# A change to a kernel

A Trainium2 kernel in raw Bass. Each change is traced through the code before it is run; then its result is given, and at the end why.

## The inputs

From the reference program:

~~~python
D_MODEL = 1024
BATCH = 1
SEQ = 128
DEPTH = 2
DEC_BATCH = 1
DEC_SEQ = 256
PAST_LEN = 128
GRID_W = 64
N_MIXERS = 2
N_RWKV_LAYERS = (DEPTH + 1) // 2
N_NA_LAYERS = DEPTH // 2
HEAD_DIM = 64
N_HEADS = D_MODEL // HEAD_DIM
DECAY_LORA = 64
ICLR_LORA = 64
GATE_LORA = 128
WIN_ROWS = 8
WIN_COLS = 16
N_GROUPS = 4
EXPERTS_PER_GROUP = 4
N_EXPERTS = N_GROUPS * EXPERTS_PER_GROUP
TOP_K_IN_GROUP = 2
D_EXPERT = 256
N_MOD = 6
NORM_EPS = 1e-6
GN_EPS = 64e-5
ATTN_BLOCK = 128
kernel_name = 'bidir_rwkv7_natten_hmoe_step'
~~~

The reference program's inputs, by name, type and shape:

~~~text
x_prompt: float32 [1, 128, 1024]
x_sample: float32 [1, 256, 1024]
c: float32 [1, 1024]
state_rwkv: float32 [1, 1, 2, 16, 64, 64]
cache_na_k: float32 [1, 1, 128, 16, 64]
cache_na_v: float32 [1, 1, 128, 16, 64]
c_ctx: float32 [1024]
norm_mix: float32 [2, 1024]
norm_ffn: float32 [2, 1024]
ada_w: float32 [2, 1024, 6144]
ada_b: float32 [2, 6144]
rwkv_mu: float32 [1, 6, 1024]
rwkv_w_r: float32 [1, 1024, 1024]
rwkv_w_k: float32 [1, 1024, 1024]
rwkv_w_v: float32 [1, 1024, 1024]
rwkv_w_o: float32 [1, 1024, 1024]
rwkv_w0: float32 [1, 2, 1024]
rwkv_w1: float32 [1, 2, 1024, 64]
rwkv_w2: float32 [1, 2, 64, 1024]
rwkv_a0: float32 [1, 2, 1024]
rwkv_a1: float32 [1, 2, 1024, 64]
rwkv_a2: float32 [1, 2, 64, 1024]
rwkv_g1: float32 [1, 1024, 128]
rwkv_g2: float32 [1, 128, 1024]
rwkv_k_k: float32 [1, 1024]
rwkv_k_a: float32 [1, 1024]
rwkv_r_k: float32 [1, 16, 64]
rwkv_lnx_g: float32 [1, 1024]
rwkv_lnx_b: float32 [1, 1024]
na_w_qkv: float32 [1, 1024, 3072]
na_w_o: float32 [1, 1024, 1024]
na_rpb: float32 [1, 16, 15, 31]
moe_w_grp: float32 [2, 1024, 4]
moe_b_grp: float32 [2, 4]
moe_w_exp: float32 [2, 1024, 16]
moe_b_exp: float32 [2, 16]
moe_w1: float32 [2, 16, 1024, 256]
moe_w3: float32 [2, 16, 1024, 256]
moe_w2: float32 [2, 16, 256, 1024]
final_norm: float32 [1024]
~~~

## The kernel

This version passes the check below. Parts that the changes do not touch are left out, as marked.

~~~python
from contextlib import ExitStack
import numpy as np
import concourse.bass as bass
from concourse import mybir
F32 = mybir.dt.float32
BF16 = mybir.dt.bfloat16
I32 = mybir.dt.int32
ALU = mybir.AluOpType
ACT = mybir.ActivationFunctionType
AX = mybir.AxisListType
P = 128
D = 1024
DC = D // P
CTX, LAT = 128, 256
T = CTX + LAT
NT = T // P
H, HD = 16, 64
NS = 6
PIECE = 2048
NE, DE = 16, 256
# ... lines 21 to 32 left out
GRID, ROWS = 64, LAT // 64
# ... lines 34 to 59 left out
    earlier = s[:, None] < s[None, :]
# ... lines 61 to 102 left out
        self.ident = sb("ident", [P, P])
# ... lines 104 to 112 left out
        self.s0t = sb("s0t", [P, 2, DC, HD])
# ... lines 114 to 126 left out
        self.psum = ctx.enter_context(nc.psum_tensor("psum", [P, 8, 512], F32))
# ... lines 128 to 136 left out
    def sem(self, name):
        self.phase_sems.append(self.nc.alloc_semaphore(name=name))
        return self.phase_sems[-1]
# ... lines 140 to 195 left out
    slot, before = n % NS, n - NS
# ... lines 197 to 199 left out
        sem, value = k.used[before]
# ... lines 201 to 218 left out
def phase_inputs(k):
    nc, a = k.nc, k.a
    consts_in, vec_in, x_in = k.sem("consts_in"), k.sem("vec_in"), k.sem("x_in")
    vec_t, vec_ok, x_t, x_half = k.sem("vec_t"), k.sem("vec_ok"), k.sem("x_t"), k.sem("x_half")
    sig_c = k.sem("sig_c")
    rows = [k.ws[0:n, 128 * i:128 * i + 128] for i, n in enumerate((128, 48, 96))]
# ... lines 225 to 231 left out
    def _(block):
        @block.sync
        def _(sp):
            sp.dma_start(k.ident[:], a["c_ident"]).then_inc(consts_in, 16)
# ... lines 236 to 242 left out
        def _(act):
# ... lines 244 to 254 left out
            nc.scalar.copy(x3[:, 4:8, :], k.psum[:, 4:8, 0:T]).then_inc(x_half, 1)
# ... lines 256 to 262 left out
        def _(pe):
# ... lines 264 to 271 left out
            pe.wait_ge(x_in, 32)
# ... lines 273 to 296 left out
class Norm:
# ... lines 298 to 307 left out
        at = self.SQ
# ... lines 309 to 342 left out
    def broadcast(self, pe):
        pe.wait_ge(self.inverted, 1)
        for n in range(NT):
            last = self.k.nc.tensor.matmul(self.rstd[:, P * n:P * n + P], self.inverse[:, n:n + 1].to_broadcast([P, P]), self.k.ident[:],
# ... lines 347 to 353 left out
        at = self.mod_at + DC
        self.k.nc.vector.scalar_tensor_tensor(self.gs, self.k.mod[:, at:at + DC, :], 1.0,
                                              self.gain.unsqueeze(2).to_broadcast([P, DC, 2]), ALU.add, ALU.mult).then_inc(self.gained, 1)
    def shift_act(self, act, part):
        act.wait_ge(self.gained, 1)
        for c in part:
            act.wait_ge(self.scaled, c + 1)
            for s, (t0, t1) in enumerate(((0, CTX), (CTX, T))):
                self.k.nc.scalar.activation(self.h[:, c, t0:t1], self.tmp[:, c, t0:t1], ACT.Identity,
                                            bias=self.k.mod[:, self.mod_at + c, s:s + 1], scale=self.gs[:, c, s:s + 1]).then_inc(self.moved, 1)
    def shift_on(self, eng, ops, part):
        eng.wait_ge(self.gained, 1)
        for c in part:
            eng.wait_ge(self.scaled, c + 1)
            for s, (t0, t1) in enumerate(((0, CTX), (CTX, T))):
                ops.tensor_scalar(self.h[:, c, t0:t1], self.tmp[:, c, t0:t1], self.gs[:, c, s:s + 1],
# ... lines 370 to 375 left out
def phase_ada(k):
# ... lines 377 to 380 left out
    rows = k.ws[:, 0:512]
# ... lines 382 to 385 left out
    def _(block):
        @block.tensor
        def _(pe):
# ... lines 389 to 405 left out
            for t in range(4):
                last = nc.tensor.transpose(k.psum[:, 1, P * t:P * t + P], rows[:, P * t:P * t + P], k.ident[:])
# ... lines 408 to 412 left out
        def _(act):
# ... lines 414 to 418 left out
            nc.scalar.copy(rows, k.psum[:, 0, :]).then_inc(copied, 1)
# ... lines 420 to 439 left out
def phase_rwkv_project(k):
    nc = k.nc
    first = k.taken
# ... lines 443 to 449 stand in the diff
    FREE = [0, 0, 0, 8, 9, 11]
# ... lines 451 to 453 left out
    zeros, zero_ok, zero_out = k.slab[:, S_NKK, 0:512], k.sem("zero_ok"), k.sem("zero_out")
# ... lines 455 to 475 stand in the diff
        @block.tensor
# ... lines 477 to 525 left out
        def _(sp):
# ... lines 527 to 530 left out
            for i, name in enumerate(("rwkv_w2", "rwkv_a2")):
                sp.dma_start(k.slab[:, S_Y, D * i:D * i + D], k.a[name][0].rearrange("d r n -> (d r) n")).then_inc(lora_in, 16)
# ... lines 533 to 539 stand in the diff
            nc.gpsimd.tensor_copy(k.level[:].rearrange("p d l t -> p (d l t)"), masks[:, 4 * P:4 * P + 2 * len(LEVELS) * HD]).then_inc(masks_ok, 1)
            nc.gpsimd.tensor_copy(k.lower[:], masks[0:64, 4 * P + 2 * len(LEVELS) * HD:]).then_inc(masks_ok, 1)
        @block.scalar
        def _(act):
# ... lines 544 to 550 left out
            act.dma_start(masks[:, 4 * P:4 * P + 2 * len(LEVELS) * HD], k.a["c_level"]).then_inc(masks_in, 16)
            act.dma_start(masks[:, 4 * P + 2 * len(LEVELS) * HD:], k.a["c_lower"]).then_inc(masks_in, 16)
# ... lines 553 to 555 left out
            for d in range(2):
                act.dma_start(k.ws[0:HD, STATE[d]:STATE[d] + D].rearrange("i (h j) -> i h j", h=H),
# ... lines 558 to 567 left out
            for c in range(DC):
                act.wait_ge(proj, c + 1)
                nc.scalar.copy(r3[:, c, :], bank(c)[:, 0:T]).then_inc(read_out, 1)
# ... lines 571 to 575 left out
            nc.scalar.copy(t2, bank(DC + 1)[:, 0:T]).then_inc(read_out, 1)
# ... lines 577 to 580 left out
            for c in range(DC):
                act.wait_ge(proj, o + 1)
                nc.scalar.copy(k3[:, c, :], bank(o)[:, 0:T]).then_inc(read_out, 1)
                o += 1
            for j in range(4):
                for n in range(NT):
                    act.wait_ge(proj, o + 1)
                    nc.scalar.copy(v3[:, n, 256 * j:256 * j + 256], bank(o)[:, 0:256]).then_inc(read_out, 1)
# ... lines 589 to 592 left out
STATE = (2048, 6912)
ADA = [(0, j) for j in range(4, 12)] + [(1, j) for j in range(12)]
ADA_SLOTS = (5, 0, 1, 2)
def load_ada(k, eng, i):
    n, half = divmod(i, 2)
    layer, j = ADA[n]
    src = k.a["ada_w"][layer].rearrange("(c p) n -> p c n", p=P)[:, 4 * half:4 * half + 4, 512 * j:512 * j + 512]
    eng.dma_start(k.ring[:, ADA_SLOTS[i % 4], :].rearrange("p (c n) -> p c n", c=4), src).then_inc(k.ada_in[i % 4], 16)
def phase_scan(k):
# ... lines 602 to 604 left out
    def pair(name):
        return [k.sem(f"scan_{name}{d}") for d in range(2)]
    exp_ar, exp_kb, exp_rest, staged, rate_ok, first_ok, tmp_ok, rest_ok = (pair(n) for n in ("exp_ar", "exp_kb", "exp_rest", "staged", "rate_ok", "first_ok", "tmp_ok", "rest_ok"))
    a_done, a_ok, t_done, t_ok, x_done, x_ok, xt_done, xt_ok = (
        pair(n) for n in ("a_done", "a_ok", "t_done", "t_ok", "x_done", "x_ok", "xt_done", "xt_ok"))
    r_done, r_ok, u_done, u_ok, y_done, y_ok = (pair(n) for n in ("r_done", "r_ok", "u_done", "u_ok", "y_done", "y_ok"))
    half_done, half_ok, late_done, u_all = (pair(n) for n in ("half_done", "half_ok", "late_done", "u_all"))
    khat_ok, kt_done, kt_ok, s_done, s_copied, s_out, s_step, s_ok = (
        pair(n) for n in ("khat_ok", "kt_done", "kt_ok", "s_done", "s_copied", "s_out", "s_step", "s_ok"))
    band_done, band_ok, band_out, x_in = (pair(n) for n in ("band_done", "band_ok", "band_out", "x_in"))
    small_in, solved, z_ok, z_out = (k.sem("scan_" + n) for n in ("small_in", "solved", "z_ok", "z_out"))
    LV = len(LEVELS)
    TILE = [(0, 0), (1, 2), (2, 1)]
    SPREAD = [(c, e) for c in range(2) for e in range(2)]
    def at(step, q, per, local):
        return q * per + (4 * per * step + local)
    ROUNDS = [(step, q) for step in range(3) for q in range(4)]
    LAST = ROUNDS[-1]
    def place(r, d):
        return ROUNDS[r][1], TILE[ROUNDS[r][0]][d], r % 2
    ada_mul, ada_ok, sel_done, sel_ok, mod_ok = (k.sem("scan_" + n) for n in ("ada_mul", "ada_ok", "sel_done", "sel_ok", "mod_ok"))
    MOD_PAIRS = len(ADA) // 2
    z_done, z_read, scanned, mid_ok, centred = (pair(n) for n in ("z_done", "z_read", "scanned", "mid_ok", "centred"))
# ... lines 628 to 633 stand in the diff
    rate_in = [k.ws[:, RATES_T + T * i:RATES_T + T * i + T] for i in range(2)]
    lora = k.slab[:, S_Y, 0:2 * D]
# ... lines 636 to 638 left out
    state = [k.ws[0:HD, at:at + D] for at in STATE]
# ... lines 640 to 643 left out
    def norms_of(v, b):
        return v[:, 6 * BATCH[b][0]:6 * BATCH[b][1]]
    class Dir:
        def __init__(self, d):
            w = k.ws[:, WORDS * d:WORDS * (d + 1)]
            lent = k.ring[:, 3 + d, :]
            self.ars, self.kbs = [], []
            for x in (w, lent):
                self.ars.append(x[:, 0:512].rearrange("p (c g t) -> p c g t", c=2, g=2))
                self.kbs.append(x[:, 512:1024].rearrange("p (g c t) -> p g c t", g=2, c=2))
# ... lines 654 to 666 left out
            self.band = lent[:, 1280:1536].rearrange("p (u n) -> p u n", u=4)
# ... lines 668 to 674 left out
            self.late = slice(64, 128) if d == 0 else slice(0, 64)
            self.early = slice(0, 64) if d == 0 else slice(64, 128)
            spots = k.a["bands"][d].rearrange("(u n) -> u n", u=4)
# ... lines 678 to 682 left out
    D2 = [Dir(0), Dir(1)]
# ... lines 684 to 687 left out
    band_blocks = (k.a["bands"].rearrange("d (b n) -> (d b) n", n=1040)[:, 0:1024]
                   .rearrange("b (i n) -> b i n", i=16)[:, :, 0:16])
    @k.block()
    def _(block):
        @block.tensor
# ... lines 693 to 698 stand in the diff
                    last.then_inc(xt_done[d], 1)
            def pairs(b, odd, g, done):
                for c in range(2):
                    for e in range(2):
                        rows = slice(64 * e, 64 * e + 64)
                        out = k.psum[:, b.bank + 2 * (1 - g) + e, 256 * c:256 * c + 256]
# ... lines 705 to 727 stand in the diff
                    for half in range(2):
                        i = 2 * n + half
                        pe.wait_ge(k.ada_in[i % 4], 16 * (i // 4 + 1))
                        w = k.ring[:, ADA_SLOTS[i % 4], :].rearrange("p (c n) -> p c n", c=4)
                        for c in range(4):
                            last = nc.tensor.matmul(k.psum[32 * c:32 * c + 32, 2, :], k.silu_c[:, 4 * half + c, to_rows], w[:, c, :],
                                                    start=i % 4 == 0, stop=i % 4 == 3)
                        last.then_inc(ada_mul, 1)
            def select(m):
                pe.wait_ge(ada_ok, m + 1)
# ... lines 738 to 741 left out
            def rates_in(lo, hi):
                for i in range(lo, hi):
# ... lines 744 to 747 left out
                    for d in range(2):
                        rows = slice(HD * d, HD * d + HD)
                        nc.tensor.matmul(z_bank(d, i), lora[rows, D * kind + c * P:D * kind + c * P + P], rate_in[kind][rows, :],
                                         start=True, stop=True).then_inc(z_done[d], 1)
            def sum_squares(lo, hi):
                for c in range(lo, hi):
# ... lines 754 to 758 left out
            def casts(lo, hi):
                for c in range(lo, hi):
                    if c >= 2:
                        pe.wait_ge(nkk_ok, c - 1)
                    for n in range(NT):
                        for e in range(2):
                            at = 6 * c + 2 * n + e
                            last = nc.tensor.matmul(k.psum[HD * e:HD * e + HD, (1, 5)[c % 2], P * n:P * n + P],
                                                    inverse[:, at:at + 1].to_broadcast([P, HD]), k.ident[:], start=True, stop=True)
# ... lines 768 to 770 left out
            rates_in(2, 6)
            pe.wait_ge(kk_floored, 1)
# ... lines 773 to 785 stand in the diff
            rates_in(12, 14)
            casts(4, 6)
            rates_in(14, 16)
            casts(6, DC)
# ... lines 790 to 801 stand in the diff
                r = 4 * step + q
                for d, b in enumerate(D2):
                    pe.wait_ge(rest_ok[d], 2 * r + 2)
                    pe.wait_ge(y_ok[d], 2 * r + 2)
                    if 1 <= r <= 4:
# ... lines 807 to 819 stand in the diff
                        if i == 0:
                            pe.wait_ge(x_in[d], 32 * r + 32)
                            pe.wait_ge(a_ok[d], 4 * r + 2)
# ... lines 823 to 828 left out
                    for d, b in enumerate(D2):
                        pe.wait_ge(t_ok[d], LV * r + i + 1)
                        if i:
                            pe.wait_ge(xt_ok[d], LV * r + i)
                        for u in range(4):
# ... lines 834 to 842 stand in the diff
                        pe.wait_ge(khat_ok[d], 2 * r + 2)
                        for g in range(2):
                            for c in range(2):
                                last = nc.tensor.transpose(k.psum[:, b.bank + 3, P * (2 * g + c):P * (2 * g + c) + P],
                                                           b.kbs[odd][:, g, c, :], k.ident[:])
# ... lines 848 to 851 left out
                if step:
                    for d, b in enumerate(D2):
                        for c, e in SPREAD:
                            rows = slice(64 * e, 64 * e + 64)
                            nc.tensor.matmul(k.psum[:, b.bank + e, 64 * c:64 * c + 64], b.ars[odd][rows, c, 0, :], b.s0[rows, c, :],
# ... lines 857 to 868 left out
                def y_values(d):
# ... lines 870 to 872 left out
                    for c, e in SPREAD:
                        rows = slice(64 * e, 64 * e + 64)
                        nc.tensor.matmul(k.psum[rows, b.bank + 3 * e, P * c:P * c + P], b.v[:, c, e, :], b.ak[:, e, c, 1, :],
                                         start=c == 0, stop=False)
                def y_state(d):
                    b = D2[d]
                    for c, e in SPREAD:
                        rows = slice(64 * e, 64 * e + 64)
                        nc.tensor.matmul(k.psum[rows, b.bank + 3 * e, P * c:P * c + P], b.s0[rows, c, :], b.ars[odd][rows, c, 1, :],
# ... lines 882 to 904 left out
                for d, b in enumerate(D2):
                    pe.wait_ge(u_all[d], r + 1)
                    if step < 2:
                        for source in range(2):
                            for c, e in SPREAD:
                                out = k.psum[64 * e:64 * e + 64, b.bank + 1, 64 * c:64 * c + 64]
                                key = b.kt[:, source, c, 64 * e:64 * e + 64]
                                val = (b.v[:, c, e, :], b.u[:, 2 * e + c, :])[source]
# ... lines 913 to 918 stand in the diff
                        out = k.psum[rows, b.bank + 3 * e, P * c:P * c + P]
# ... lines 920 to 928 stand in the diff
            def exps(d, q, n, odd, which):
                b = D2[d]
                inc, exc = (b.p[:, bass.ds(2 * q, 2), bass.ds(n, 1), lo:lo + P].squeeze(2) for lo in (1, 0))
                ar, kb = b.ars[odd], b.kbs[odd]
                ins = (exc, inc, inc) if d == 0 else (inc, exc, exc)
                for i in which:
                    dst, sign = ((ar[:, :, 0, :], -1), (ar[:, :, 1, :], -1), (kb[:, 0, :, :], 1))[i]
# ... lines 936 to 944 stand in the diff
            def mod_copy(m):
                layer, j = ADA[2 * m]
                act.wait_ge(sel_done, m + 1)
                nc.scalar.copy(k.mod[:, 48 * layer + 4 * j:48 * layer + 4 * j + 8, :].rearrange("p (b t) s -> p b t s", b=2),
                               k.psum[:, 2, 0:16].rearrange("p (t b s) -> p b t s", t=4, b=2)).then_inc(sel_ok, 1)
            def sigmoids(lo, hi):
                for i in range(lo, hi):
# ... lines 952 to 965 left out
            for d in range(2):
                act.wait_ge(centred[d], 1)
                exps(d, *place(0, d), (0, 2))
            for d in range(2):
                exps(d, *place(0, d), (1,))
            sigmoids(4, 5)
            band_copy(0)
            sigmoids(5, 10)
# ... lines 974 to 986 stand in the diff
                r = 4 * step + q
                if (step, q) != LAST:
                    for d in range(2):
                        if r:
                            act.wait_ge(y_done[d], r)
                        exps(d, *place(r + 1, d), (1,))
# ... lines 993 to 996 left out
                for i, l in enumerate(LEVELS):
                    for d, b in enumerate(D2):
                        act.wait_ge(xt_done[d], LV * r + i + 1)
                        nc.scalar.copy(b.halves(b.xt, l)[:, :, :, 1 - d, :],
                                       b.halves(k.psum[:, b.bank + 2, :].rearrange("p (u t) -> p u t", u=4), l)[:, :, :, 1 - d, :]).then_inc(xt_ok[d], 1)
                if step < 2:
                    for d, b in enumerate(D2):
                        act.wait_ge(kt_done[d], r + 1)
                        nc.scalar.copy(b.kt.rearrange("p g c f -> p (g c f)"), k.psum[:, b.bank + 3, :]).then_inc(kt_ok[d], 1)
                for d, b in enumerate(D2):
                    act.wait_ge(r_done[d], r + 1)
                    nc.scalar.copy(b.r.rearrange("p (e c) n -> p e (c n)", e=2), k.psum[:, b.bank:b.bank + 2, 0:P]).then_inc(r_ok[d], 1)
                    if r + 2 < len(ROUNDS):
                        exps(d, *place(r + 2, d), (0,))
                for d, b in enumerate(D2):
                    act.wait_ge(u_done[d], r + 1)
                    nc.scalar.copy(b.u.rearrange("p u n -> p (u n)"), k.psum[:, b.bank + 2, 0:256]).then_inc(u_ok[d], 1)
                    if r + 2 < len(ROUNDS):
                        exps(d, *place(r + 2, d), (2,))
                if step == 0:
                    for d, b in enumerate(D2):
# ... lines 1018 to 1020 left out
                        nc.scalar.copy(b.s_ctx.rearrange("p c n -> p (c n)"), k.psum[:, b.bank + 1, 0:P]).then_inc(s_copied[d], 1)
                if r + 2 < len(ROUNDS):
                    band_copy(r + 2)
        @block.vector
        def _(dve):
            def scaled_ar(d, r):
                q, n, odd = place(r, d)
                ar = D2[d].ars[odd]
                nkk = k.act3(S_NKK)[:, bass.ds(2 * q, 2), bass.ds(P * n, P)]
                dve.wait_ge(exp_ar[d], r + 1)
                nc.vector.tensor_tensor(ar[:, :, 0, :], ar[:, :, 0, :], nkk, ALU.mult).then_inc(first_ok[d], 1)
            def scaled_kb(d, r):
                b = D2[d]
                kb = b.kbs[r % 2]
                dve.wait_ge(exp_kb[d], r + 1)
                dve.wait_ge(rate_ok[d], r + 1)
                nc.vector.scalar_tensor_tensor(kb[:, 1, :, :], b.rate, -1.0, kb[:, 0, :, :], ALU.mult, ALU.mult).then_inc(first_ok[d], 1)
            def scaled_rest(d, q, n, odd, r):
                b = D2[d]
                ar, kb = b.ars[odd], b.kbs[odd]
                toks = bass.ds(P * n, P)
                res, key = (k.act3(i)[:, bass.ds(2 * q, 2), toks] for i in (S_R, S_K))
                dve.wait_ge(exp_rest[d], r + 1)
                nc.vector.tensor_tensor(ar[:, :, 1, :], ar[:, :, 1, :], res, ALU.mult).then_inc(rest_ok[d], 1)
                for c in range(2):
                    nc.vector.tensor_scalar(b.tmp[:, c, :], b.a[:, bass.ds(2 * q + c, 1), toks].squeeze(1),
# ... lines 1047 to 1051 left out
                dve.wait_ge(first_ok[d], 2 * r + 2)
                nc.vector.tensor_tensor(kb[:, 0, :, :], kb[:, 0, :, :], b.tmp, ALU.mult).then_inc(rest_ok[d], 1)
            def masked(r, d, i):
                b = D2[d]
                dve.wait_ge(a_done[d], 2 * r + i + 1)
                src = k.psum[:, b.bank + 2 * i:b.bank + 2 * i + 2, :].rearrange("p e (c g t) -> p (e c) g t", c=2, g=2)
                dst = (b.ab, b.ak)[i].rearrange("p e c g t -> p (e c) g t")
                for part, cols in ((slice(0, P), b.late), (b.early, b.early)):
                    mask = k.causal[part, d, :, cols].unsqueeze(1).to_broadcast([part.stop - part.start, 4, 2, 64])
                    nc.vector.tensor_tensor(dst[part, :, :, cols], src[part, :, :, cols], mask, ALU.mult).then_inc(a_ok[d], 1)
            def scans(lo, hi):
                for c in range(lo, hi):
                    for d in range(2):
# ... lines 1065 to 1077 stand in the diff
            def floor(b):
                dve.wait_ge(kk_summed, BATCH[b][1])
                nc.vector.tensor_scalar(norms_of(norm2, b), norms_of(sums, b), 1e-24, None, ALU.max).then_inc(kk_floored, 1)
# ... lines 1081 to 1088 stand in the diff
            for b in D2:
                nc.vector.memset(b.p[:, :, :, 0:1], 0.0).then_inc(edge_zero, 1)
            for c in range(*BATCH[0]):
                nc.vector.tensor_scalar(kk[:, c, :], k3[:, c, :], k.vec[:, V_KK + c:V_KK + c + 1], None, ALU.mult).then_inc(kk_scaled, 1)
            dve.wait_ge(edge_zero, 2)
            scans(0, 1)
            floor(0)
# ... lines 1096 to 1102 stand in the diff
                scaled_kb(d, 0)
            for d in range(2):
                scaled_rest(d, *place(0, d), 0)
            scans(2, 4)
            centre(1)
            floor(1)
# ... lines 1109 to 1124 stand in the diff
                nc.vector.memset(b.ab[b.late, :, :, :, b.early], 0.0).then_inc(y_ok[d], 1)
            for step, q in ROUNDS:
# ... lines 1127 to 1135 stand in the diff
                        src = k.psum[:, b.bank, 0:256].rearrange("p (u b m) -> p u b m", u=4, m=1 << l)
# ... lines 1137 to 1142 stand in the diff
                        src = k.psum[:, b.bank + 1, 0:256].rearrange("p (u b m) -> p u b m", u=4, m=1 << l)
                        nc.vector.tensor_tensor(early, early, src, ALU.add).then_inc(x_ok[d], 1)
                    if more:
                        scaled_rest(i, *place(r + 1, i), r + 1)
                ahead = r + 2 < len(ROUNDS)
# ... lines 1148 to 1160 left out
                if step == 1:
                    for d, b in enumerate(D2):
# ... lines 1163 to 1172 left out
                        nc.vector.tensor_tensor(k.s0t[:, d, bass.ds(2 * q, 2), :], b.s, w_mid, ALU.mult).then_inc(s_ok[d], 1)
                for d, b in enumerate(D2):
# ... lines 1175 to 1178 left out
                    for e in range(2):
                        rows = slice(64 * e, 64 * e + 64)
# ... lines 1181 to 1191 left out
        def _(pool):
            def rates(d, r):
                b, (q, n, _) = D2[d], place(r, d)
                toks = bass.ds(P * n, P)
                nc.gpsimd.tensor_tensor(b.rate, k.act3(S_NKK)[:, bass.ds(2 * q, 2), toks], b.a[:, bass.ds(2 * q, 2), toks],
# ... lines 1197 to 1220 left out
            def squares(lo, hi):
                for c in range(lo, hi):
                    if c < BATCH[0][1]:
# ... lines 1224 to 1236 left out
            for d in range(2):
                pool.wait_ge(z_read[d], len(Z))
                pool.wait_ge(first_ok[d], 2)
                pool.wait_ge(band_out[d], 32)
                rates(d, 1)
            pool.wait_ge(state_ok, 2)
            for step, q in ROUNDS:
                odd = q % 2
                r = 4 * step + q
                for d, b in enumerate(D2):
# ... lines 1247 to 1252 left out
                    nc.gpsimd.tensor_copy(b.s0, k.s0t[:, d, bass.ds(2 * q, 2), :]).then_inc(staged[d], 1)
                if step < 2:
                    for d, b in enumerate(D2):
# ... lines 1256 to 1258 left out
                        for g in range(2):
                            nc.gpsimd.tensor_tensor(b.kbs[odd][:, g, :, :], b.kbs[odd][:, g, :, :], w_end, ALU.mult).then_inc(khat_ok[d], 1)
                if r + 2 < len(ROUNDS):
                    for d in range(2):
                        pool.wait_ge(first_ok[d], 2 * r + 4)
                        pool.wait_ge(band_out[d], 32 * r + 64)
# ... lines 1265 to 1267 left out
        @block.sync
        def _(sp):
# ... lines 1270 to 1276 stand in the diff
                    sp.wait_ge(band_out[d], 32 * r + 32)
                sp.dma_start(small, band_blocks).then_inc(small_in, 16)
            def store_inverse(r):
                sp.wait_ge(z_ok, 2 * r + 2)
                if r:
                    for d in range(2):
                        sp.wait_ge(x_in[d], 32 * r)
                for i, z in enumerate((solution, solution_t)):
                    sp.dma_start(z_blocks[i], z).then_inc(z_out, 16)
            def load_inverse(r):
                sp.wait_ge(z_out, 32 * r + 32)
                for d, b in enumerate(D2):
                    if r:
                        sp.wait_ge(late_done[d], r)
                    sp.dma_start(b.xt, b.z_rows[1]).then_inc(x_in[d], 16)
                for d, b in enumerate(D2):
                    if r and r <= 8:
                        sp.wait_ge(s_done[d], r)
                    sp.dma_start(b.x, b.z_rows[0]).then_inc(x_in[d], 16)
# ... lines 1296 to 1300 left out
            for step, q in ROUNDS:
# ... lines 1302 to 1320 left out
def residual(k, dve, x, c, acc, gate_at, sem):
    for s, (t0, t1) in enumerate(((0, CTX), (CTX, T))):
        k.nc.vector.scalar_tensor_tensor(x[:, c, t0:t1], acc[:, t0:t1], k.mod[:, gate_at + c, s:s + 1], x[:, c, t0:t1],
                                         ALU.mult, ALU.add).then_inc(sem, 1)
def phase_rwkv_out(k):
# ... lines 1326 to 1331 left out
    (block_in, cast_in, x_in, rates_sum, bonus_a, bonus_b, bonus_t, mean_done, less_mean, y_squared, var_done, var_eps, var_root,
# ... lines 1333 to 1342 left out
    def _(block):
        @block.tensor
        def _(pe):
# ... lines 1346 to 1355 left out
            for c in range(DC):
                if c >= 2:
                    pe.wait_ge(bonus_ok, c - 1)
                for n in range(NT):
                    last = nc.tensor.transpose(k.psum[:, 5 + c % 2, P * n:P * n + P], v3[:, n, P * c:P * c + P], k.ident[:])
# ... lines 1361 to 1365 left out
            pe.wait_ge(x_in, 32)
# ... lines 1367 to 1423 left out
        def _(act):
            for c in range(DC):
# ... lines 1426 to 1429 left out
                nc.scalar.copy(af[:, c, :], k.psum[:, 3 + c % 2, 0:T]).then_inc(bonus_read, 1)
            act.wait_ge(var_eps, 1)
            nc.scalar.activation(root, var, ACT.Sqrt).then_inc(var_root, 1)
            for c in range(DC):
                act.wait_ge(x_turned, c + 1)
                nc.scalar.copy(x[:, c, :], k.psum[:, 3 + c % 2, 0:T]).then_inc(x_read, 1)
# ... lines 1436 to 1446 left out
        def _(dve):
            nc.vector.tensor_scalar(omka2, k.omka[:], 2.0, None, ALU.mult).then_inc(omka2_ok, 1)
            dve.wait_ge(omka2_ok, 1)
            for c in range(DC):
                dve.wait_ge(mean_done, c + 1)
                nc.vector.scalar_tensor_tensor(y[:, c, :], k.psum[:, c % 2, 0:T], -1.0 / HD, y[:, c, :], ALU.mult, ALU.add).then_inc(less_mean, 1)
# ... lines 1453 to 1465 left out
            nc.vector.tensor_scalar(var, k.psum[0:H, 2, 0:T], 1.0 / HD, GN_EPS, ALU.mult, ALU.add).then_inc(var_eps, 1)
# ... lines 1467 to 1490 left out
def load_router(k, layer, eng, sem):
# ... lines 1492 to 1494 left out
    for n, lo, hi in (("grp", 0, 4), ("exp", 4, 20)):
        eng.dma_start(w[:, :, lo:hi], a["moe_w_" + n][layer].rearrange("(c p) n -> p c n", p=P)).then_inc(sem, 16)
        eng.dma_start(bias[:, lo:hi], a["moe_b_" + n][layer].partition_broadcast(P)).then_inc(sem, 16)
    eng.dma_start(k.ws[:, 180:192], a["c_order"]).then_inc(sem, 16)
    eng.dma_start(k.ws[:, 1024:1024 + P + 2 * NT + THRESHOLDS + 2 * PAIRS], a["c_count"]).then_inc(sem, 16)
def phase_router(k, layer, h_slab):
# ... lines 1501 to 1505 left out
    h, rows = k.act3(h_slab), k.tok3(S_R)
# ... lines 1507 to 1514 left out
    at = [192]
# ... lines 1516 to 1527 left out
    at[0] = 1200
# ... lines 1529 to 1537 left out
    both, ones = k.ones16[:, P:P + NT * NE], k.ones16[:, 0:P]
# ... lines 1539 to 1545 left out
    def _(block):
# ... lines 1547 to 1590 left out
        def _(act):
# ... lines 1592 to 1596 left out
            nc.scalar.activation(gexp, rel, ACT.Exp).then_inc(exps, 1)
            act.wait_ge(top_ok, 1)
            nc.scalar.activation(e2, m2_of, ACT.Exp).then_inc(exps, 1)
# ... lines 1600 to 1606 left out
        def _(dve):
# ... lines 1608 to 1677 left out
            dve.wait_ge(exps, 2)
# ... lines 1679 to 1685 left out
def phase_moe(k, layer, x_slab, name, v_gain, mod_at):
# ... lines 1687 to 1710 left out
    rows = [k.slab[:, S_R, D * i:D * i + D] for i in range(2)]
# ... lines 1712 to 1738 left out
    def _(block):
# ... lines 1740 to 1863 left out
        def _(act):
# ... lines 1865 to 1873 left out
            for s in range(PAIRS):
# ... lines 1875 to 1884 left out
                nc.scalar.copy(ys[s % 2][0:n, 0:512], k.psum[0:n, 5, :]).then_inc(y_half0, 1)
# ... lines 1886 to 1944 left out
def phase_qkv(k):
# ... lines 1946 to 1965 left out
    def _(block):
# ... lines 1967 to 2003 left out
        def _(act):
# ... lines 2005 to 2010 left out
            for half in range(2):
                for e in range(6):
                    row = e + 5 - half
                    src = bass.AP(tensor=a["scratch"].tensor, offset=row * P, ap=[[1, GRID], [15 * P, H], [1, GRID]])
                    act.dma_start(bias[64 * half:64 * half + 64, :, e, :], src).then_inc(bias_in, 16)
            for o in range(28):
                act.wait_ge(proj, o + 1)
                if o < 8:
                    nc.scalar.mul(q3[:, o, CTX:T].rearrange("p (r n) -> p r n", n=GRID),
                                  bank(o)[:, CTX:T].rearrange("p (r n) -> p r n", n=GRID)[:, :, ::-1], HD ** -0.5).then_inc(q_lat, 1)
                    nc.scalar.mul(q3[:, o, 0:CTX], bank(o)[:, 0:CTX], HD ** -0.5).then_inc(read_out, 1)
                elif o < 16:
                    nc.scalar.copy(k3[:, o - 8, :], bank(o)[:, 0:T]).then_inc(read_out, 1)
                else:
                    j, n = divmod(o - 16, NT)
                    nc.scalar.copy(v3[:, n, 256 * j:256 * j + 256], bank(o)[:, 0:256]).then_inc(read_out, 1)
        @block.vector
        def _(dve):
# ... lines 2029 to 2033 left out
            for g in range(4):
                part = bias[:, 4 * g:4 * g + 4].rearrange("p h e n -> p (h e) n")
                nc.vector.tensor_tensor(part, part, cap.unsqueeze(1).to_broadcast([P, 24, GRID]), ALU.min).then_inc(capped, 1)
            dve.wait_ge(kc_done, 1)
            nc.vector.tensor_copy(kc.rearrange("p c t -> p (c t)").rearrange("p (b n) -> p b n", b=2), k.psum[:, 6:8, :]).then_inc(kc_ok, 1)
def phase_attention(k):
# ... lines 2040 to 2052 left out
        at = 1792 * (c % 3) + LK * (2 * e + t)
        return k.ws[:, at:at + LK]
    def probs_ctx(c, e):
        at = 1792 * (c % 3) + 4 * LK + CTX * e
# ... lines 2057 to 2059 left out
        at = PT + 1792 * (c % 2) + (1024 * e + 256 * j)
        return k.ws[:, at:at + 256]
    def turned_ctx(c, e):
        at = PT + 1792 * (c % 2) + 768 + 128 * e
# ... lines 2064 to 2070 left out
    def _(block):
        @block.tensor
        def _(pe):
            def scores(c, t):
                if c:
                    pe.wait_ge(e_ok, EXPS * (c - 1) + (6, EXPS)[t])
                toks = slice(CTX + P * t, CTX + P * t + P)
# ... lines 2078 to 2145 left out
        def _(act):
            def exps(c, u):
                if u == 0 and c >= 3:
                    act.wait_ge(t_done, 4 * (c - 2))
                e, t = UNITS[u]
                top = stats(c, 6 + u, 1)
                act.wait_ge(lat_max, 4 * c + u + 1)
                nc.scalar.activation(probs(c, e, t)[:, 0:LAT], probs(c, e, t)[:, 0:LAT], ACT.Exp, bias=top, scale=-1.0,
                                     accum_out=stats(c, 16 + u, 1)).then_inc(e_ok, 1)
                nc.scalar.activation(probs(c, e, t)[:, LAT:LK], score_bank(e, t)[:, LAT:LK], ACT.Exp, bias=top,
                                     accum_out=stats(c, 20 + u, 1)).then_inc(e_ok, 1)
                if t == 0:
                    nc.scalar.activation(probs_ctx(c, e), score_bank(e, 0)[:, LK:LK + CTX], ACT.Exp,
                                         bias=stats(c, SELF_TOP[e], 1), accum_out=stats(c, 24 + e, 1)).then_inc(e_ok, 1)
            def turn_out(c, e):
# ... lines 2161 to 2163 left out
                if e == 0:
                    at = PT + 1792 * (c % 2) + 512
                    nc.scalar.copy(k.ws[:, at:at + 512], k.psum[:, 5, :]).then_inc(pt_act, 1)
                else:
                    nc.scalar.copy(turned(c, 1, 2), k.psum[:, 5, 0:256]).then_inc(pt_act, 1)
# ... lines 2169 to 2175 left out
        def _(dve):
# ... lines 2177 to 2185 left out
            def lat_maxima(c, u):
                e, t = UNITS[u]
                lo = GRID * (2 - 2 * t)
# ... lines 2189 to 2330 left out
def kernel(**inputs):
# ... lines 2332 to 2344 left out
    a["bands"] = nc.dram_tensor("bands", (2, 4 * 8320), F32, kind="Internal").ap()
# ... lines 2346 to 2350 left out
~~~

## The check

Each version is built for the chip and then run in the instruction-level simulator with its race detector on. The run must end, and the outputs must be finite and agree with the reference within bounds. A version can fail by a data race, a semaphore race, a deadlock, NaN or inf, wrong values, a read of memory that it has not written, or a refusal by the build. The simulator fills memory that was never written with NaN and refuses most reads of bytes that still belong to an earlier tile.

## Change 1, to the kernel above

~~~diff
--- before.py
+++ after.py
@@ -443,7 +443,7 @@
     k.taken += 14
     mixed, prepared = k.sem("mixed"), k.sem("mix_prepared")
     proj, read_out = k.sem("proj"), k.sem("proj_read")
-    step, step_late = k.sem("shift_step"), k.sem("shift_step_late")
+    step = k.sem("shift_step")
     h, both = k.act3(S_PF), k.act3(S_PB)
     MU = [0, 1, 4, 5, 2, 3]
     mix = [k.act3(i) for i in (S_AF, S_AB, S_Y, S_AF, S_AB, S_AF)]
@@ -455,21 +455,22 @@
     masks, masks_in, tables_in, masks_ok = k.ws[:, 8000:8000 + 4 * P + 2 * len(LEVELS) * HD + 256], k.sem("late_masks_in"), k.sem("tables_in"), k.sem("masks_ok")
     def bank(o):
         return k.psum[:, o % 8, :]
-    def add_sides(ops, lo, hi, sem):
+    def add_sides(lo, hi):
         for t0, t1_ in ((0, CTX), (CTX, T)):
-            ops.tensor_tensor(both[:, lo:hi, t0 + 1:t1_ - 1], h[:, lo:hi, t0:t1_ - 2], h[:, lo:hi, t0 + 2:t1_], ALU.add).then_inc(sem, 1)
-            ops.tensor_copy(both[:, lo:hi, t0:t0 + 1], h[:, lo:hi, t0 + 1:t0 + 2]).then_inc(sem, 1)
-            ops.tensor_copy(both[:, lo:hi, t1_ - 1:t1_], h[:, lo:hi, t1_ - 2:t1_ - 1]).then_inc(sem, 1)
+            nc.vector.tensor_tensor(both[:, lo:hi, t0 + 1:t1_ - 1], h[:, lo:hi, t0:t1_ - 2], h[:, lo:hi, t0 + 2:t1_], ALU.add).then_inc(step, 1)
+            nc.vector.tensor_copy(both[:, lo:hi, t0:t0 + 1], h[:, lo:hi, t0 + 1:t0 + 2]).then_inc(step, 1)
+            nc.vector.tensor_copy(both[:, lo:hi, t1_ - 1:t1_], h[:, lo:hi, t1_ - 2:t1_ - 1]).then_inc(step, 1)
     @k.block()
     def _(block):
         @block.vector
         def _(dve):
-            add_sides(nc.vector, 0, 4, step)
+            add_sides(0, 4)
             dve.wait_ge(step, 6)
             for i, mu in enumerate(MU):
                 for c in range(DC):
                     if i == 0 and c == 4:
-                        dve.wait_ge(step_late, 6)
+                        add_sides(4, DC)
+                        dve.wait_ge(step, 12)
                     dve.wait_ge(prepared, DC * i + c + 1)
                     nc.vector.scalar_tensor_tensor(mix[i][:, c, :], both[:, c, :], k.vec[:, V_MU + 8 * mu + c:V_MU + 8 * mu + c + 1],
                                                    mix[i][:, c, :], ALU.mult, ALU.add).then_inc(mixed, 1)
@@ -533,7 +534,6 @@
             sp.wait_ge(lora_in, 32)
         @block.gpsimd
         def _(pool):
-            add_sides(nc.gpsimd, 4, DC, step_late)
             nc.gpsimd.memset(zeros, 0.0).then_inc(zero_ok, 1)
             pool.wait_ge(masks_in, 48)
             nc.gpsimd.tensor_copy(k.causal[:].rearrange("p d k t -> p (d k t)"), masks[:, 0:4 * P]).then_inc(masks_ok, 1)
@@ -628,6 +628,7 @@
     kk_scaled, kk_ready, kk_squared, kk_summed, kk_floored, kk_rooted, kk_inverse, cast_done, nkk_ok, state_turned, state_ok, edges_ok, edge_zero = (
         k.sem("scan_" + n) for n in ("kk_scaled", "kk_ready", "kk_squared", "kk_summed", "kk_floored", "kk_rooted", "kk_inverse", "cast_done",
                                      "nkk_ok", "state_turned", "state_ok", "edges_ok", "edge_zero"))
+    band_half = k.sem("scan_band_half")
     BATCH = [(0, 2), (2, DC)]
     CENTRES = [(0, 2), (2, 4), (4, DC)]
     Z = [(kind, c) for lo, hi in BATCH for kind in range(2) for c in range(lo, hi)]
@@ -693,6 +694,8 @@
         def _(pe):
             def turn_x(r, i):
                 for d, b in enumerate(D2):
+                    if i == 0:
+                        pe.wait_ge(a_ok[d], 4 * r + 4)
                     pe.wait_ge(x_ok[d], LV * r + i + 1)
                     for u in range(4):
                         last = nc.tensor.transpose(k.psum[:, b.bank + 2, P * u:P * u + P], b.x[:, u, :], k.ident[:])
@@ -705,23 +708,24 @@
                         last = nc.tensor.matmul(out.rearrange("p (g t) -> p g t", g=2), b.kbs[odd][rows, g, c, :],
                                                 b.ars[odd][rows, c, :, :], start=True, stop=True)
                 last.then_inc(done, 1)
-            def bands(r):
+            def bands(r, part):
                 odd = r % 2
-                for d in range(2):
-                    pe.wait_ge(first_ok[d], 2 * r + 2)
-                for half in range(2):
-                    if half:
-                        for d in range(2):
-                            pe.wait_ge(band_done[d], 2 * r + 1)
+                if part:
+                    pe.wait_ge(band_half, r + 1)
+                for d, b in enumerate(D2):
+                    if part == 0:
+                        pe.wait_ge(first_ok[d], 2 * r + 2)
                     for c in range(2):
-                        for d, b in enumerate(D2):
-                            e = (half + d) % 2
-                            rows = slice(64 * e, 64 * e + 64)
-                            sides = (b.ars[odd][rows, c, 0, :], b.kbs[odd][rows, 1, c, :])
-                            last = nc.tensor.matmul(k.psum[:, b.bank + 2, P * (2 * e + c):P * (2 * e + c) + P], sides[d], sides[1 - d],
-                                                    start=True, stop=True)
-                            if c == 1:
-                                last.then_inc(band_done[d], 1)
+                        for e in range(2):
+                            h = (e + part) % 2
+                            rows, toks = slice(64 * e, 64 * e + 64), slice(64 * h, 64 * h + 64)
+                            sides = (b.ars[odd][rows, c, 0, toks], b.kbs[odd][rows, 1, c, toks])
+                            at = 256 * d + 64 * (2 * e + c)
+                            last = nc.tensor.matmul(k.psum[toks, 6, at:at + 64], sides[d], sides[1 - d], start=True, stop=True)
+                    if part:
+                        last.then_inc(band_done[d], 1)
+                if part == 0:
+                    last.then_inc(band_half, 1)
             def modulate(m):
                 for n in (2 * m, 2 * m + 1):
                     to_rows = slice(2, 34) if n % 2 == 0 else slice(0, 32)
@@ -773,13 +777,13 @@
             sum_squares(2, 4)
             pe.wait_ge(kk_inverse, 1)
             casts(0, 2)
-            bands(0)
+            for part in range(2):
+                bands(0, part)
             pe.wait_ge(nkk_ok, 1)
             sum_squares(4, 7)
             rates_in(6, 8)
             sum_squares(7, DC)
             rates_in(8, 12)
-            pe.wait_ge(band_ok[0], 2)
             modulate(0)
             pe.wait_ge(kk_inverse, 2)
             casts(2, 4)
@@ -790,12 +794,12 @@
             for d in range(2):
                 pe.wait_ge(z_read[d], len(Z))
                 for c in range(DC):
-                    last = nc.tensor.transpose(k.psum[:, 4 * d, HD * c:HD * c + HD], state[d][:, c * P:c * P + P], k.ident[0:HD, 0:HD])
+                    last = nc.tensor.transpose(k.psum[:, 4 * d + 3, HD * c:HD * c + HD], state[d][:, c * P:c * P + P], k.ident[0:HD, 0:HD])
             last.then_inc(state_turned, 1)
-            pe.wait_ge(ada_ok, 1)
-            pe.wait_ge(band_ok[1], 2)
-            bands(1)
-            pe.wait_ge(state_ok, 2)
+            for d in range(2):
+                pe.wait_ge(band_ok[d], 1)
+            for part in range(2):
+                bands(1, part)
             pe.wait_ge(nkk_ok, DC)
             for step, q in ROUNDS:
                 odd = q % 2
@@ -807,13 +811,15 @@
                         pe.wait_ge(s_copied[d], r)
                     pairs(b, odd, 1, a_done[d])
                     if d == 0 and r < MOD_PAIRS:
-                        if r == 0:
-                            pe.wait_ge(band_ok[0], 4)
                         select(r)
                 for d, b in enumerate(D2):
                     if d == 0 and r < MOD_PAIRS:
                         pe.wait_ge(sel_ok, r + 1)
-                    pe.wait_ge(band_ok[d], 2 * min(r + 2, len(ROUNDS)))
+                    if r == 0:
+                        pe.wait_ge(state_ok, d + 1)
+                    if d == 1:
+                        for n in range(2):
+                            pe.wait_ge(band_ok[n], min(r + 2, len(ROUNDS)))
                     pairs(b, odd, 0, a_done[d])
                 for i, l in enumerate(LEVELS):
                     for d, b in enumerate(D2):
@@ -834,9 +840,6 @@
                             last = nc.tensor.matmul(k.psum[:, b.bank + 1, 64 * u:64 * u + 64], b.xt[:, u, :], b.t1[:, u, :],
                                                     start=True, stop=True)
                         last.then_inc(x_done[d], 1)
-                    if i == 0:
-                        for d in range(2):
-                            pe.wait_ge(a_ok[d], 4 * r + 4)
                     turn_x(r, i)
                 if step < 2:
                     for d, b in enumerate(D2):
@@ -913,6 +916,8 @@
                                 w, x = (val, key) if step == 0 else (key, val)
                                 last = nc.tensor.matmul(out, w, x, start=source == 0 and c == 0, stop=source == 1 and c == 1)
                         last.then_inc(s_done[d], 1)
+                if r + 2 < len(ROUNDS):
+                    bands(r + 2, 0)
                 for d, b in enumerate(D2):
                     for c, e in SPREAD:
                         rows = slice(64 * e, 64 * e + 64)
@@ -920,9 +925,8 @@
                         last = nc.tensor.matmul(out, b.u[:, 2 * e + c, :], b.ab[:, e, c, 1, :], start=False, stop=c == 1)
                     last.then_inc(y_done[d], 1)
                 if r + 2 < len(ROUNDS):
-                    bands(r + 2)
+                    bands(r + 2, 1)
                 if r + 1 < MOD_PAIRS:
-                    pe.wait_ge(band_ok[0], 2 * min(r + 3, len(ROUNDS)))
                     modulate(r + 1)
         @block.scalar
         def _(act):
@@ -936,9 +940,8 @@
                     nc.scalar.activation(dst, ins[i], ACT.Exp, scale=DECAY * (sign if d == 0 else -sign)).then_inc((exp_ar, exp_rest, exp_kb)[i][d], 1)
             def band_copy(r):
                 for d, b in enumerate(D2):
-                    act.wait_ge(band_done[d], 2 * r + 2)
-                    for h in (slice(0, 64), slice(64, 128)):
-                        nc.scalar.copy(b.band[h], k.psum[h, b.bank + 2, :].rearrange("p (u t) -> p u t", u=4)[:, :, h]).then_inc(band_ok[d], 1)
+                    act.wait_ge(band_done[d], r + 1)
+                    nc.scalar.copy(b.band.rearrange("p u n -> p (u n)"), k.psum[:, 6, 256 * d:256 * d + 256]).then_inc(band_ok[d], 1)
             def rows_copy(m):
                 act.wait_ge(ada_mul, 4 * m + 4)
                 nc.scalar.copy(D2[0].rows, k.psum[:, 2, :]).then_inc(ada_ok, 1)
@@ -974,13 +977,13 @@
             roots(1)
             sigmoids(10, 16)
             rows_copy(0)
-            for d in range(2):
-                act.wait_ge(centred[d], 2)
-                exps(d, *place(1, d), (0, 2))
             for d, b in enumerate(D2):
                 act.wait_ge(centred[d], 3)
                 nc.scalar.activation(k.ep0[:, d, :, :], b.p[:, :, :, 0], ACT.Exp, scale=DECAY).then_inc(edges_ok, 1)
                 nc.scalar.activation(k.epe[:, d, :, :], b.p[:, :, :, P], ACT.Exp, scale=-DECAY).then_inc(edges_ok, 1)
+            for d in range(2):
+                act.wait_ge(centred[d], 2)
+                exps(d, *place(1, d), (0, 2))
             band_copy(1)
             for step, q in ROUNDS:
                 odd = q % 2
@@ -1065,13 +1068,13 @@
                         p = k.slab[:, (S_PF, S_PB)[d], :].rearrange("p (c t) -> p c t", c=DC)
                         dve.wait_ge(z_read[d], Z.index((0, c)) + 1)
                         nc.vector.tensor_tensor_scan(p[:, c, :], reset, p[:, c, :], 0.0, ALU.mult, ALU.add).then_inc(scanned[d], 1)
-            def centre(b):
+            def centre(b, ways=(0, 1)):
                 lo, hi = (NT * c for c in CENTRES[b])
-                for d in range(2):
+                for d in ways:
                     p = k.slab[:, (S_PF, S_PB)[d], :].rearrange("p (n t) -> p n t", t=P + 1)[:, lo:hi, :]
                     dve.wait_ge(scanned[d], CENTRES[b][1])
                     nc.vector.tensor_copy(mid[d][:, lo:hi], p[:, :, P // 2]).then_inc(mid_ok[d], 1)
-                for d in range(2):
+                for d in ways:
                     p = k.slab[:, (S_PF, S_PB)[d], :].rearrange("p (n t) -> p n t", t=P + 1)[:, lo:hi, :]
                     dve.wait_ge(mid_ok[d], b + 1)
                     nc.vector.tensor_tensor(p, p, mid[d][:, lo:hi].unsqueeze(2).to_broadcast([P, hi - lo, P + 1]), ALU.subtract).then_inc(centred[d], 1)
@@ -1081,8 +1084,8 @@
             def invert(b):
                 dve.wait_ge(kk_rooted, b + 1)
                 nc.vector.reciprocal(norms_of(inverse, b), norms_of(norm, b)).then_inc(kk_inverse, 1)
-            def divide(b):
-                for c in range(*BATCH[b]):
+            def divide(lo, hi):
+                for c in range(lo, hi):
                     dve.wait_ge(cast_done, c + 1)
                     nc.vector.scalar_tensor_tensor(kk[:, c, :], kk[:, c, :], -1.0, k.psum[:, (1, 5)[c % 2], 0:T],
                                                    ALU.mult, ALU.mult).then_inc(nkk_ok, 1)
@@ -1096,7 +1099,7 @@
             scans(1, 2)
             centre(0)
             invert(0)
-            divide(0)
+            divide(0, 2)
             dve.wait_ge(nkk_ok, 2)
             for d in range(2):
                 scaled_ar(d, 0)
@@ -1109,16 +1112,19 @@
             scans(4, 6)
             invert(1)
             scans(6, DC)
-            divide(1)
+            divide(2, 4)
+            centre(2, (0,))
+            divide(4, 6)
+            centre(2, (1,))
+            divide(6, DC)
             dve.wait_ge(nkk_ok, DC)
             for d in range(2):
                 scaled_ar(d, 1)
                 scaled_kb(d, 1)
-            centre(2)
             dve.wait_ge(state_turned, 1)
             dve.wait_ge(edges_ok, 4)
             for d, (e, n) in enumerate(((k.ep0, 1), (k.epe, 2))):
-                nc.vector.tensor_tensor(k.s0t[:, d, :, :], k.psum[:, 4 * d, :].rearrange("p (c i) -> p c i", c=DC),
+                nc.vector.tensor_tensor(k.s0t[:, d, :, :], k.psum[:, 4 * d + 3, :].rearrange("p (c i) -> p c i", c=DC),
                                         e[:, d, :, n:n + 1].to_broadcast([P, DC, HD]), ALU.mult).then_inc(state_ok, 1)
             for d, b in enumerate(D2):
                 nc.vector.memset(b.ak[b.late, :, :, :, b.early], 0.0).then_inc(y_ok[d], 1)
@@ -1127,9 +1133,9 @@
                 odd = q % 2
                 r = 4 * step + q
                 more = (step, q) != LAST
-                for i in range(2):
-                    for d in range(2):
-                        masked(r, d, i)
+                masked(r, 0, 0)
+                masked(r, 1, 0)
+                masked(r, 0, 1)
                 for i, l in enumerate(LEVELS):
                     for d, b in enumerate(D2):
                         dve.wait_ge(t_done[d], LV * r + i + 1)
@@ -1137,6 +1143,8 @@
                         mask = k.level[:, d, i, :].rearrange("p (b m) -> p b m", m=1 << l)
                         nc.vector.tensor_tensor(b.t1.rearrange("p u (b m) -> p u b m", m=1 << l), src,
                                                 mask.unsqueeze(1).to_broadcast([P, 4, 64 >> l, 1 << l]), ALU.mult).then_inc(t_ok[d], 1)
+                    if i == 0:
+                        masked(r, 1, 1)
                     for d, b in enumerate(D2):
                         early = b.halves(b.x, l)[:, :, :, d, :]
                         dve.wait_ge(x_done[d], LV * r + i + 1)
@@ -1270,7 +1278,7 @@
             new = k.a["new_state"][0, 0]
             def fetch_small(r):
                 for d, b in enumerate(D2):
-                    sp.wait_ge(band_ok[d], 2 * r + 2)
+                    sp.wait_ge(band_ok[d], r + 1)
                     for h in range(2):
                         sp.dma_start(b.band_rows[h], b.band[64 * h:64 * h + 64]).then_inc(band_out[d], 16)
                 for d in range(2):
~~~

### Trace

1. The diff, hunk by hunk.
 - `step_late` goes. `add_sides` is vector-only, over `both` (S_PB) and `h` (S_PF), counted on `step` to 6 and then 12. The Pool call is removed.
 - `band_half` is a new semaphore.
 - `turn_x` gains `a_ok[d] >= 4r+4` at i = 0. The same wait leaves the level loop.
 - `bands(r, part)` writes only 64x64 blocks, all in PSUM bank 6, with columns `256*d + 64*(2e+c)`. `band_done[d]` now counts 1 per round.
 - The prologue drops a `band_ok` wait before `modulate(0)`. The state transposes move from banks 0/4 to 3/7. The waits before `bands(1)` change.
 - Pairs at g = 0 gain `state_ok` and `band_ok` waits.
 - `bands(r+2, 0)` goes before the last y matmuls and `bands(r+2, 1)` after them. `modulate(r+1)` loses a wait.
 - `band_copy` becomes one flat [128, 256] copy. ACT does the edge exponentials before `exps` of round 1.
 - `centre` takes `ways`, and `divide` takes a range. DVE interleaves them and reads the state from banks 3/7.
 - `masked(r,1,1)` moves behind the first level's `t_ok`. `fetch_small` waits for `r + 1`.

2. `add_sides`. Can a mix read `both` before it is written? Channels 0..3 are covered by `step >= 6`. At i = 0, c = 4 the second call adds six increments on the same engine, and `dve.wait_ge(step, 12)` follows, so chunks 4..7 are complete. Later mixes come after that. The regions of the two calls are disjoint. Pool's next instruction, `memset(zeros)`, uses S_NKK. This closes.

3. Band values. For part 0, `h = e`; for part 1, `h = 1 - e`. Each (d, c, e) therefore gets token block h = 0 once and h = 1 once, at partitions 64h and columns 256d + 64u with u = 2e + c. `b.band` is [P, 4, 64] at `lent[:, 1280:1536]`, so the flat copy of 256 columns puts block u, half h where the old copy did. All the matmuls are single ones with `start=True, stop=True`, so cleared bits harm no open group. The y groups are in banks 0, 3, 4 and 7.

4. Row tiles within bank 6. In part 0, rows 0:64 write partitions 0:64 and rows 64:128 write 64:128; part 1 swaps them. Do two row tiles meet in one quadrant? `pe.wait_ge(band_half, r + 1)` stands between the parts, and part 0's last matmul (d = 1, c = 1, e = 1) raises it. The Trainium skill on TensorE has matmuls complete in program order, so all eight have finished. Within a part the quadrants differ, which the PSUM page measures as clean, although it also quotes AWS's stricter rule for row tiles in one bank. `band_half` is 1 after round 0's part 0, 2 after round 1's and 12 at the end, so its counts fit.

5. Bank 6 across engines. Part 1 runs d = 0 first: four matmuls, then `last.then_inc(band_done[d], 1)` on `band_done[0]`. With no wait, the loop goes on to d = 1 and issues four more matmuls into `k.psum[toks, 6, 256:512]`.
 On ACT, `band_copy(r)` begins with `act.wait_ge(band_done[0], r + 1)` and copies `k.psum[:, 6, 0:256]`, all 128 partitions.
 For r = 0, `band_done[0] = 1` releases the copy while the d = 1 writes of part 1 are still to come. They write both halves, partitions 64:128 for e = 0 and 0:64 for e = 1. Only `band_done[1]` marks their end, and ACT waits for it only after the first copy.
 Does anything else order them? Part 1 of d = 1 has no wait, because `first_ok` is taken only under `part == 0`. The `band_ok` wait in the prologue comes after both parts. The bytes are disjoint (columns 0:256 against 256:512), but bank and quadrants are the same. The PSUM page says that a TensorE write and a ScalarE read in one bank and quadrant raise a collision even at disjoint columns. The pair is unordered.

6. Is it also unordered in a middle and a last round? At r = 4, `bands(6, 1)` follows the y matmuls. ACT reaches `band_copy(6)` once `band_done[0] >= 7`, and the d = 1 matmuls of part 1 follow that increment directly. `bands(11, 1)` in round 9 has the same shape. Before the change the two directions used banks 2 and 6, so ACT read bank 2 while PE could only be writing bank 6. The kernel elsewhere orders disjoint columns too: PE waits `kk_floored >= 1` before `sum_squares(2, 4)`, though where `sums` lies is left out.

7. Reuse of bank 6 by other work. Pairs of d = 1 at g = 0 write banks 6 and 7. Before them come `band_ok[0]` and `band_ok[1] >= min(r+2, 12)`: 2 at r = 0, 7 at r = 5, 12 at r = 11. ACT has done band copies 0..r+1 by the end of round r-1, so there is no cycle. `bands(r+2, 0)` follows both `u_all` waits, as the old call did.

8. Could `bands(r+2, 0)` before `y_done` deadlock? It needs `first_ok >= 2r+6`, hence `exp_ar` and `exp_kb` of r+2. ACT issues these after `r_done` and `u_done`, both before this point on PE. Pool's rates need `band_out` of round r+1, which is already banded. The DVE lines that call the scaling are left out; `ahead` is set before the y loop. Nothing printed makes a cycle.

9. Banks 3/7 for the state. At r = 0, pairs of g = 1 write banks 0, 1, 4, 5, and g = 0 first waits `state_ok >= d + 1`, which DVE raises in order of d. That protects banks 3 and 7. What used banks 3 and 7 before is partly left out; the `z_read` waits precede the transposes.

10. Masks and centring. At i = 0, DVE waits for `t_done`, which needs only `a_ok >= 4r+2` from the early masks. `masked(r,1,1)` then brings `a_ok[1]` to 4r+4 before `turn_x` overwrites bank 6. For centring, ACT's edges wait `centred[1] >= 3`, which needs `divide(4, 6)` and so `casts(4, 6)`. Neither depends on the moved `exps`. No cycle.

11. Weighing. The counts, values and other bank reuses close on the printed lines. What stays open is step 5: ACT's read of bank 6 for direction 0 against PE's writes for direction 1, met first at r = 0 and again each round. The doubt is whether the detector reports a bank conflict at disjoint columns; since PSUM bank conflicts count as data races, the forecast is a data race.

Verdict before the run: it fails with a data race (chance of passing: 24 in 100).

### Result

The version failed with a data race.

~~~text
PsumBankConflict: PSUM bank conflict (core 0): Activation READ(psum) and the earlier PE WRITE(psum) both use PSUM bank 6, partitions 0-31, and nothing orders them: the earlier instruction is PE instruction #369 and engine Activation is only synchronized with PE instructions through #365.
Prior Instruction I-1034 :  PE Matmult out=[dt.float32@psum_set+3520:[[4096, 64], [1, 64]]] in=[dt.float32@ws_set+627712:[[9728, 64], [1, 64]], dt.float32@ws_set+628352:[[9728, 64], [1, 64]]] start_tensor_calc=True stop_tensor_calc=True tile_size=(64, 64) tile_position=(64, 0)  update:S[scan_band_done1]++1
Current Instruction I-3796 : ACT TensorCopy wait:S[scan_band_done0]>=1 out=[dt.float32@ring_set+7424:[[12288, 128], [1, 256]]] in=[dt.float32@psum_set+3072:[[4096, 128], [1, 256]]]  update:S[scan_band_ok0]++1
~~~

## Trying a fix

Step 5 of the trace found this fault: ACT's I-3796 waits for `scan_band_done0` >= 1 and reads bank 6 at 3072, while PE's I-1034, at 3520 (column 448, direction 1), raises `scan_band_done1`. `band_copy` has to hold both counts before its first read.

~~~diff
--- before.py
+++ after.py
@@ -940,6 +940,7 @@
                     nc.scalar.activation(dst, ins[i], ACT.Exp, scale=DECAY * (sign if d == 0 else -sign)).then_inc((exp_ar, exp_rest, exp_kb)[i][d], 1)
             def band_copy(r):
+                for n in range(2):
+                    act.wait_ge(band_done[n], r + 1)
                 for d, b in enumerate(D2):
-                    act.wait_ge(band_done[d], r + 1)
                     nc.scalar.copy(b.band.rearrange("p u n -> p (u n)"), k.psum[:, 6, 256 * d:256 * d + 256]).then_inc(band_ok[d], 1)
             def rows_copy(m):
~~~

Both copies now follow all of part 1, and the next bands or pairs in bank 6 wait for `band_ok` of both directions. Part 1 of direction 1 takes no wait of its own, so the added wait closes no cycle, and the counts stay at one per round. The risk is a second fault hidden by the first: the state's move to banks 3 and 7 and the reordered prologue rest partly on left-out lines. A pass is more likely. Chance of passing: 76 in 100.

The patched version passed the check.

The run confirms that the fault is gone in the simulator, and that no later one shows; the patched version was not run on a chip. The patch cures the fault: it gives up only the overlap of ACT's first copy with direction 1's part 1 matmuls. It does not touch the matmuls within one part: those of e = 0 and e = 1 are different row tiles that write different quadrants of bank 6 with no wait between them. The change's other hunks passed together; no run tested one alone.

## Why change 1 failed

The deciding rule is the Trainium skill's PSUM page: a TensorE write and a ScalarE read on one bank × quadrant collide even at disjoint columns, with status 1004 and mostly wrong data read. A chip can be harmed whenever the accesses overlap. Before the change each direction had its own bank, `b.bank + 2`, so ACT's first copy and PE's remaining writes were kept apart.

The trace in hindsight. Step 5 decided it. One clause of step 4 claims more than its source: the PSUM page measures different quadrants of one bank as clean for two different engines, not for two TensorE row tiles, so only AWS's stricter rule speaks to that case. By that rule different row tiles may not access one bank at the same time; the old code gave each half of a direction's bank one row tile and put a wait between the halves. The pass in the simulator does not show that a chip accepts the new form. Step 1 also says loosely that the g = 0 pairs gain `band_ok` waits: the old code already waited on `band_ok[d]` there, and the change rewrites that wait. Neither slip bears on the verdict. Step 11's doubt, whether the checker reports disjoint columns, is settled by the message. Step 8 leaned on the left-out DVE scaling calls, step 9 on left-out users of banks 3 and 7, and step 6 on an unseen place for `sums`. The patched version passed with the early `bands(r + 2, 0)` and the moved state banks, so in the simulator the doubts of steps 8 and 9 close too; the run does not show where `sums` lies.

To carry over. When outputs that had a PSUM bank each are packed into one bank, check that every matmul into a bank and quadrant that another engine reads either ends before the read or waits for it, and not merely the matmuls that write the columns being read.
